# A change to a kernel

A Trainium2 kernel in Tile. Each change is traced through the code before it is run; then its result is given, and at the end why.

## The inputs

From the reference program:

~~~python
D_MODEL = 1024
BATCH = 1
SEQ = 512
DEPTH = 1
CTX_LEN = 256
GRID_W = 64
N_MOD = 6
ADA_SCALE = 0.5
LN_EPS = 1e-5
DN_ALPHA = (2 * DEPTH) ** 0.25
DN_BETA = (8 * DEPTH) ** -0.25
SSD_HEADS = 8
SSD_HEAD_DIM = 64
SSD_INNER = SSD_HEADS * SSD_HEAD_DIM
SSD_GROUPS = 2
SSD_STATE = 128
SSD_CONV = 3
SSD_CHUNK = 128
SSD_XBC = SSD_INNER + 2 * SSD_GROUPS * SSD_STATE
RWKV_HEADS = 4
RWKV_HEAD_DIM = 64
RWKV_WIDTH = RWKV_HEADS * RWKV_HEAD_DIM
RWKV_DECAY_LORA = 64
RWKV_ICLR_LORA = 64
RWKV_GATE_LORA = 128
RWKV_COLS = 3 * RWKV_WIDTH + 2 * RWKV_DECAY_LORA + 2 * RWKV_ICLR_LORA + RWKV_GATE_LORA
RWKV_LNX_EPS = 64e-5
GLA_HEADS = 4
GLA_KEY_DIM = 32
GLA_VAL_DIM = 64
GLA_K_WIDTH = GLA_HEADS * GLA_KEY_DIM
GLA_V_WIDTH = GLA_HEADS * GLA_VAL_DIM
GLA_GATE_LORA = 16
GLA_GATE_NORMALIZER = 16.0
GLA_CHUNK = 16
MIX_WIDTH = SSD_INNER + RWKV_WIDTH + GLA_V_WIDTH
N_EXPERTS = 64
TOP_K = 8
N_GROUPS = 8
TOPK_GROUPS = 4
EXPERT_DIM = 256
SHARED_DIM = 256
ROUTED_SCALE = 2.5
def setup_inputs(seed=0):
    out = dict(first_inputs(seed))
    for name, value in second_inputs(seed + 1).items():
        if name != "x":
            out[name + "_2"] = value
    return out
def setup_inputs(seed=0):
    import zlib
    import numpy as np
    out = dict(_drawn_inputs(seed))
    spreads = {}
    factors = {'ssd_conv_b': 3.512,
     'ssd_d': 3.195,
     'rwkv_w2': 3.695,
     'rwkv_a0': 6.4,
     'rwkv_kk': 2.67,
     'rwkv_lnx_w': 3.084,
     'rwkv_lnx_b': 4.662,
     'gla_norm_w': 2.88,
     'g_subln_2': 3.53,
     'g_ffn_2': 2.874,
     'g_final_2': 2.796}
    for name, (base, spread) in spreads.items():
        noise = np.random.default_rng([zlib.crc32(name.encode()), seed]).standard_normal(out[name].shape)
        drawn = base * np.exp(spread * noise) if base else spread * noise
        out[name] = jnp.asarray(drawn.astype(out[name].dtype))
    for name, factor in factors.items():
        out[name] = (out[name] * factor).astype(out[name].dtype)
    return out
~~~

## The kernel

This version passes the check below. Parts that the changes do not touch are left out, as marked.

~~~python
import math
from collections import deque
from contextlib import ExitStack
import numpy as np
import concourse.bacc as bacc
import concourse.bass as bass
import concourse.tile as tile
from concourse import mybir
from concourse._compat import with_exitstack
from concourse.bass_utils import run_bass_kernel_spmd
F32 = mybir.dt.float32
F32R = mybir.dt.float32r
# ... lines 13 to 16 left out
OP = mybir.AluOpType
# ... lines 18 to 20 left out
P = 128
D = 1024
KT = D // P
T = 512
TC = 256
TA = T + TC
NT = T // P
# ... lines 28 to 36 left out
class Kernel:
    def __init__(self, ctx, tc, I, out, dbg=None):
        self.ctx, self.tc, self.nc, self.I, self.out = ctx, tc, tc.nc, I, out
        self.dbg = dbg
        self.nacc = 4
    def dump(self, name, ap):
        if self.dbg is not None:
            self.dbg(self.nc, name, ap)
    def pool(self, name, bufs=1, space=None, ctx=None, side=None):
        kw = {"space": space} if space is not None else {}
        if side is not None:
            kw["side"] = side
        if space != DRAM:
            kw["reuse_waits"] = "tile"
        return (ctx or self.ctx).enter_context(self.tc.tile_pool(name=name, bufs=bufs, **kw))
    def acc(self, name):
        return self.ps.tile([P, 512], F32, tag="acc", name=name, bufs=self.nacc)
    def sm(self, name):
        return self.ps.tile([P, 512], F32, tag="sm", name=name, bufs=4)
    def split(self, h, l, src):
        nc = self.nc
        nc.scalar.copy(h, src)
        nc.vector.tensor_tensor(l, src, h.bitcast(F32), OP.subtract)
    def mm3(self, out, ah, al, bh, bl, start, stop):
        mm = self.nc.tensor.matmul
        mm(out, ah, bh, start=start, stop=False)
        mm(out, ah, bl, start=False, stop=False)
        mm(out, al, bh, start=False, stop=stop)
    def rstd(self, out, var, scale, eps):
        nc = self.nc
        p, n = var.shape[0], var.free_size()
        nc.vector.tensor_scalar(out, var, scale, eps, OP.mult, OP.add)
        nc.gpsimd.tensor_tensor(out, out, self.mhalf[:p, :n], OP.pow)
    def ln_stats(self, pool, x, eps, tag):
        nc = self.nc
        st = pool.tile([P, 2, 6], F32, tag=tag + "st", name=tag + "st")
        mv = pool.tile([P, 2], F32, tag=tag + "mv", name=tag + "mv")
        for g in range(2):
            nc.vector.bn_stats(st[:, g, :], x[:, g * 512:(g + 1) * 512])
        nc.vector.bn_aggr(mv, st)
        rs = pool.tile([P, 1], F32, tag=tag + "rs", name=tag + "rs")
        self.rstd(rs, mv[:, 1:2], 1.0, eps)
        return mv[:, 0:1], rs
    def consts(self):
        nc = self.nc
        cp = self.cp = self.pool("const")
        c = cp.tile([P, CONST_COLS], F32, name="cst")
        nc.sync.dma_start(c, self.I["consts"])
        o = 0
        for name, n in CONSTS:
            setattr(self, name, c[:, o:o + n])
            o += n
        self.identb = cp.tile([P, P], BF16, name="identb")
        nc.vector.tensor_copy(self.identb, self.ident)
        self.identr = cp.tile([P, P], F32R, name="identr")
        nc.vector.tensor_copy(self.identr, self.ident)
        self.cs = cp.tile([P, 2, 8], F32, name="cs")
        self.x = cp.tile([P, NT, D], F32, name="x")
    def mixer_consts(self, ctx):
        nc = self.nc
        cm = self.pool("mconst", ctx=ctx)
        self.pcol = cm.tile([P, NPC], F32, name="pcol")
        nc.sync.dma_start(self.pcol, self.I["pcol"])
        nc.scalar.activation(self.cs.rearrange("p a k -> p (a k)"), self.pcol[:, 0:16], AF.Silu)
        c = cm.tile([P, MCONST_COLS], F32, name="mcst")
        o = 0
        for name, n in MCONSTS:
            setattr(self, name, c[:, o:o + n])
            o += n
        self.mask64 = [self.mask_f, self.mask_b]
        self.prow = cm.tile([P, NPR], F32, name="prow")
        self.lev = cm.tile([P, 2, 2, P], mybir.dt.uint8, name="lev")
        self.sc1 = cm.tile([P, 2, 8], F32, name="sc1")
        self.sh1 = cm.tile([P, 2, 8], F32, name="sh1")
        def rest(pool):
            nc.sync.dma_start(c, self.I["mconsts"])
            nc.sync.dma_start(self.prow, self.I["prow"].to_broadcast([P, NPR]))
            lf = pool.tile([P, 2 * 2 * P], F32, name="levf", bufs=1)
            nc.sync.dma_start(lf, self.I["levels"])
            nc.gpsimd.tensor_copy(self.lev.rearrange("p a b c -> p (a b c)"), lf)
        return rest
    def ada_load(self, n, w):
# ... lines 119 to 138 stand in the diff
                nc.tensor.matmul(pc[:, j * 2:j * 2 + 2], m[:, j * P:(j + 1) * P], self.ident[:2, :2], start=True, stop=True)
            pv = pc[:, :8].rearrange("p (j r) -> p r j", r=2)
            ks = slice(n % 2 * 4, n % 2 * 4 + 4)
            if n < 2:
                nc.vector.tensor_copy(self.sh1[:, :, ks], pv)
            else:
                nc.vector.tensor_scalar(self.sc1[:, :, ks], pv, 1.0, None, OP.add)
    def ada_rest(self, chunks, w):
        nc = self.nc
        for n in chunks:
            m = self.ada_chunk(n, *self.ada_load(n, w), 1)
            which, half = n // 2, n % 2
            if which == 4:
                nc.vector.tensor_scalar(m, m, 1.0, None, OP.add)
            nc.sync.dma_start(self.mods[which - 2:which - 1, half * 512:half * 512 + 512], m)
    def make_u(self, rest, prep, each):
        nc, I = self.nc, self.I
        V, G = nc.vector, nc.gpsimd
        up = self.up
        self.uh = up.tile([P, KT, TA], F32R, name="uh")
        self.ul = up.tile([P, KT, TA], F32R, name="ul")
        with ExitStack() as cx:
            lp = self.pool("lnp", bufs=2, ctx=cx, side="right")
            l1 = self.pool("lnp1", ctx=cx, side="right")
# ... lines 163 to 201 stand in the diff
        n = sum(n for _, n in W_IN[i:i + 1])
        if pool:
            raw = pool.tile([P, KT * n], F32, name=name + "r", bufs=1)
        else:
            raw = self.x.rearrange("p a n -> p (a n)")[:, i % 2 * 1920:][:, :KT * n]
        nc.sync.dma_start(raw, self.I["w_in1_pack"][:, o:o + KT * n])
        h = self.wp.tile([P, KT, 272], F32R, tag="wh", name=name + "h")[:, :, :n]
        l = self.wp.tile([P, KT, 272], F32R, tag="wl", name=name + "l")[:, :, :n]
        self.split(h, l, raw.rearrange("p (k n) -> p k n", k=KT))
        return h, l
    def feat(self, w, j, n, name, x_only):
        h, l = w
        px = self.acc(name + "x")
        res = [px[:n, :T]]
        for k in range(KT):
            self.mm3(px[:n, :T], h[:, k, j:j + n], l[:, k, j:j + n], self.uh[:, k, TC:], self.ul[:, k, TC:],
                     k == 0, k == KT - 1)
        if not x_only:
            pc = self.acc(name + "c")
            for k in range(KT):
                self.mm3(pc[:n, :TC], h[:, k, j:j + n], l[:, k, j:j + n], self.uh[:, k, :TC], self.ul[:, k, :TC],
                         k == 0, k == KT - 1)
            res.append(pc[:n, :TC])
        return res
    def toks(self, w, j, n, t, name, out=None):
        h, l = w
        pm = self.acc(name)[:, :n] if out is None else out
        s = slice(t * P, (t + 1) * P)
        for k in range(KT):
            self.mm3(pm, self.uh[:, k, s], self.ul[:, k, s], h[:, k, j:j + n], l[:, k, j:j + n], k == 0, k == KT - 1)
        return pm
    def project(self, cx, cs, rest):
        nc, I = self.nc, self.I
        mx = self.mx
        pc = self.pcol
        self.omx = mx.tile([P, 9], F32, name="omx")
        self.omc = mx.tile([P, 9], F32, name="omc")
        mu = [pc[:, PC["mu"] + s * 9:PC["mu"] + s * 9 + 9] for s in range(4)]
        self.mu = mu
        nc.vector.tensor_tensor(self.omc, mu[0], mu[1], OP.add)
        nc.vector.tensor_tensor(self.omx, mu[2], mu[3], OP.add)
        nc.vector.tensor_tensor(self.omx, self.omx, self.omc, OP.add)
        for o in (self.omc, self.omx):
            nc.vector.tensor_scalar(o, o, -1.0, 1.0, OP.mult, OP.add)
        self.kT = mx.tile([P, 2, TA], F32, name="kT")
        self.rT = mx.tile([P, 2, T], F32, name="rT")
        self.twT = mx.tile([P, TA], F32, name="twT")
# ... lines 249 to 256 stand in the diff
            (h, l), ps = first
            for m in range(2):
                j = slice(m * P, m * P + P)
                for pm, ts in zip(ps[m], (slice(TC, TA), slice(0, TC))):
                    self.mm3(pm[:, :ts.stop - ts.start], h[:, k, j], l[:, k, j], self.uh[:, k, ts], self.ul[:, k, ts], k == 0, k == KT - 1)
        self.make_u(rest, prep, each)
        ms = self.ms = self.pool("ms", ctx=cs, side="right")
        for m in range(2):
            self.shift(self.kT[:, m], [first[1][m][0], first[1][m][1][:, :TC]], 2 + m)
        w = self.wgran(1, "wwd")
        self.shift(self.twT, self.feat(w, 0, P, "pwd", False), 6)
        nc.scalar.activation(self.twT, self.twT, AF.Tanh)
        self.shift(self.adT, self.feat(w, P, P, "pad", False), 7)
        with ExitStack() as cx:
            vp = self.pool("vp", ctx=cx)
            w = self.wgran(2, "wv")
            vT = vp.tile([P, 2, TA], F32, name="vT")
            for m in range(2):
                self.shift(vT[:, m], self.feat(w, m * P, P, f"pv{m}", False), 4 + m)
            self.to_tok(self.v_tok, [vT[:, 0], vT[:, 1]], NTA)
        w = self.wgran(3, "wr")
        for m in range(2):
            self.shift(self.rT[:, m], self.feat(w, m * P, P, f"pr{m}", True), m)
        self.gdr = mx.tile([P, T], F32, name="gdr")
        self.gqT = ms.tile([P, T], F32, name="gqT")
        w = self.wgran(4, "wgd")
        self.shift(self.gdr, self.feat(w, 0, P, "pgd", True), 8)
        nc.scalar.activation(self.gdr, self.gdr, AF.Tanh, scale=0.5)
        nc.vector.tensor_scalar(self.gdr, self.gdr, 0.5, 0.5, OP.mult, OP.add)
        p = self.feat(w, P, P, "pgq", True)
        nc.scalar.activation(self.gqT, p[0], AF.Copy, scale=32 ** -0.5)
        self.xs_tok = ms.tile([P, NTA, 512], F32, name="xs_tok")
        self.b_tok = ms.tile([P, NTA, 256], F32, name="b_tok")
        self.bmT = ms.tile([P, 2, TA], F32, name="bmT")
        self.cmT = ms.tile([P, 2, T], F32, name="cmT")
        with ExitStack() as cx:
            xp = self.pool("xp", bufs=2, ctx=cx)
            for g in range(4):
                w = self.wgran(5 + g, f"wx{g}")
                xsT = None
                for m in range(2):
                    j = g * 2 + m
                    if g < 2:
                        if m == 0:
                            xsT = xp.tile([P, 2, TA], F32, tag="xsT", name=f"xsT{g}", bufs=1)
                        dst = xsT[:, m]
                    else:
                        dst = self.bmT[:, m] if g == 2 else self.cmT[:, m]
                    self.conv(xp, dst, self.feat(w, m * P, P, f"px{j}", g == 3), j)
                if g < 2:
                    self.to_tok(self.xs_tok[:, :, g * 256:g * 256 + 256], [xsT[:, 0], xsT[:, 1]], NTA)
                elif g == 2:
                    self.to_tok(self.b_tok, [self.bmT[:, 0], self.bmT[:, 1]], NTA)
        self.dtt = ms.tile([P, NTA, 16], F32, name="dtt")
        self.zs = ms.tile([P, NT, 512], F32, name="zs")
        self.gv = ms.tile([P, NTA, 256], F32, name="gv")
        self.ogs = ms.tile([P, NT, 256], F32, name="ogs")
        self.gkT = ms.tile([P, TA], F32, name="gkT")
        self.gdT = ms.tile([32, TA], F32, name="gdT")
        w = self.wgran(9, "wgv")
        for t in range(NTA):
            p = self.toks(w, 0, 272, t, f"pgv{t}")
            nc.scalar.copy(self.gv[:, t], p[:, :256])
            nc.vector.tensor_tensor(self.dtt[:, t], p[:, 256:272], self.prow[:, PR["dt_bias"]:PR["dt_bias"] + 16], OP.add)
        w = self.wgran(10, "wgk")
        p = self.feat(w, 0, P, "pgk", False)
        nc.scalar.copy(self.gkT[:, TC:], p[0])
        nc.scalar.copy(self.gkT[:, :TC], p[1])
        p = self.feat(w, P, 32, "pgdd", False)
        nc.scalar.copy(self.gdT[:, TC:], p[0])
        nc.scalar.copy(self.gdT[:, :TC], p[1])
        for g in range(2):
            w = self.wgran(11 + g, f"wz{g}")
            for t in range(NT):
                nc.scalar.activation(self.zs[:, t, g * 256:g * 256 + 256], self.toks(w, 0, 256, t + 2, f"pz{g}{t}"), AF.Silu)
        w = self.wgran(13, "wog")
        for t in range(NT):
            nc.scalar.activation(self.ogs[:, t], self.toks(w, 0, 256, t + 2, f"pog{t}"), AF.Silu)
    def shift(self, dst, p, j):
        nc = self.nc
# ... lines 337 to 340 left out
        nc.scalar.activation(dx, x, AF.Copy, scale=self.omx[:, j:j + 1])
# ... lines 342 to 346 left out
        if len(p) > 1:
            c, dc = p[1], dst[:, :TC]
            nc.scalar.activation(dc, c, AF.Copy, scale=self.omc[:, j:j + 1])
            stt(dc[:, 1:], c[:, :TC - 1], m[0], dc[:, 1:], OP.mult, OP.add)
            stt(dc[:, :TC - 1], c[:, 1:], m[1], dc[:, :TC - 1], OP.mult, OP.add)
    def conv(self, pool, dst, p, j):
# ... lines 353 to 357 left out
        for (x, o, n) in ((p[0], TC, T), (p[1], 0, TC)) if both else ((p[0], TC, T),):
            y = dst[:, o:o + n] if both else dst
            nc.scalar.activation(y, x, AF.Identity, bias=b, scale=w[1])
# ... lines 361 to 363 left out
    def to_tok(self, dst, feats, n):
        nc = self.nc
        for t in range(0, n, 2):
            pt = self.sm("tt")
            for a in range(2):
                for m in range(2):
                    nc.tensor.transpose(pt[:, (a * 2 + m) * P:(a * 2 + m + 1) * P],
                                        feats[m][:, (t + a) * P:(t + a + 1) * P], self.ident)
            nc.vector.tensor_copy(dst[:, t:t + 2, :], pt.rearrange("p (a c) -> p a c", a=2))
    def ssd(self):
        nc = self.nc
        V, G = nc.vector, nc.gpsimd
        FWD, BWD = [0, 1, 2, 3, 4, 5], [1, 0, 5, 4, 3, 2]
        with ExitStack() as cx:
# ... lines 378 to 382 left out
            nc.scalar.activation(tmp, tmp, AF.Exp, scale=-1.0)
            nc.scalar.activation(tmp, tmp, AF.Ln, bias=1.0)
# ... lines 385 to 388 left out
            pa = self.sm("acs")
# ... lines 390 to 393 left out
            pb = self.sm("tot")
# ... lines 395 to 398 left out
            V.tensor_tensor(dend, tot, acs, OP.subtract)
# ... lines 400 to 403 left out
            for d, order in ((0, FWD), (1, BWD)):
                prev = None
                for n, t in enumerate(order):
# ... lines 407 to 412 left out
                    ph = self.sm(f"st{d}{t}")
# ... lines 414 to 418 left out
                    if prev is None:
                        nc.scalar.copy(H, p3)
# ... lines 421 to 424 left out
            for t in range(2, NTA):
                xt = t - 2
                ts_, xs_ = slice(t * P, (t + 1) * P), slice(xt * P, (xt + 1) * P)
                pcb = self.sm(f"cb{t}")[:, :256].rearrange("p (g l) -> p g l", g=2)
                for g in range(2):
                    nc.tensor.matmul(pcb[:, g], self.bmT[:, g, ts_], self.cmT[:, g, xs_], start=True, stop=True)
                sc, xdt = [], []
                for d, tri in ((0, self.triu), (1, self.tril)):
# ... lines 433 to 438 left out
                    S = s2.tile([P, 8, P], F32, tag=f"sc{d}", name=f"sc{d}{t}")
                    for g in range(2):
                        pl = self.sm(f"seg{t}{d}{g}").rearrange("p (h l) -> p h l", l=P)
# ... lines 442 to 445 left out
                        V.tensor_tensor(Sg, pl, bc(acs[:, t, d * 8 + g * 4:d * 8 + g * 4 + 4], P), OP.subtract)
# ... lines 447 to 449 left out
                    sc.append(S)
                py = self.sm(f"y{t}").rearrange("p (h v) -> p h v", v=64)
                for h in range(8):
                    for d in range(2):
                        nc.tensor.matmul(py[:, h], sc[d][:, h], xdt[d][:, h], start=(d == 0), stop=(d == 1))
# ... lines 455 to 458 left out
                for d in range(2):
                    po = self.sm(f"yo{t}{d}")
# ... lines 461 to 485 left out
    def cums(self, pool, src, d, tag):
        nc = self.nc
        L = pool.tile([P, TA], F32, tag=tag + "L", name=tag + "L")
        E = pool.tile([P, TA], F32, tag=tag + "E", name=tag + "E")
# ... lines 490 to 493 left out
        if d == 0:
            nc.gpsimd.tensor_tensor(E, L, src, OP.subtract)
        else:
            E3 = E.rearrange("p (c t) -> p c t", t=64)
            nc.gpsimd.tensor_tensor(E3, bc(tot, 64), L3, OP.subtract)
            nc.gpsimd.tensor_tensor(L, E, src, OP.add)
        return L, E, tot
    def gla(self):
        nc = self.nc
        V, G = nc.vector, nc.gpsimd
        FWD, BWD = [0, 1, 2, 3, 4, 5], [1, 0, 5, 4, 3, 2]
        with ExitStack() as cx:
# ... lines 506 to 517 left out
            for d, order in ((0, FWD), (1, BWD)):
# ... lines 519 to 521 left out
                for o, n in ((0, TC), (TC, T)):
                    pg = self.sm(f"pg{d}{o}")[:, :n]
# ... lines 524 to 526 left out
                nc.scalar.activation(ab, ab, AF.Exp, scale=-1.0)
                nc.scalar.activation(ab, ab, AF.Ln, bias=1.0)
                V.scalar_tensor_tensor(g, g, 0.0, ab, OP.min, OP.subtract)
# ... lines 530 to 532 left out
                nc.scalar.activation(dc, tot, AF.Exp, scale=1 / 16.0)
# ... lines 534 to 538 left out
                V.tensor_tensor(a3, L3, bc(mid, 64), OP.subtract)
# ... lines 540 to 543 left out
                nc.scalar.activation(ex[:, TC:], arg[:, TC:], AF.Exp, scale=-1 / 16.0)
                V.tensor_tensor(kc, ex[:, TC:], self.gkT[:, TC:], OP.mult)
                nc.scalar.activation(qx, arg[:, TC:], AF.Exp, scale=1 / 16.0)
                V.tensor_tensor(qx, qx, self.gqT, OP.mult)
                qq = gp.tile([P, T], F32, tag=f"qq{d}", name=f"qq{d}")
                nc.scalar.activation(qq, L[:, TC:], AF.Exp, scale=1 / 16.0)
                V.tensor_tensor(qq, qq, self.gqT, OP.mult)
                ke = gp.tile([P, TA], F32, tag="gt", bufs=4, name=f"gke{d}")
                V.tensor_tensor(ke.rearrange("p (c t) -> p c t", t=64), bc(tot, 64), L3, OP.subtract)
                nc.scalar.activation(ke, ke, AF.Exp, scale=1 / 16.0)
# ... lines 554 to 556 left out
                for t in order:
                    pt = self.sm(f"gkt{d}{t}")[:, :P]
                    nc.tensor.transpose(pt, ke[:, t * P:(t + 1) * P], self.ident)
                    kt = g2.tile([P, P], F32, tag="gkt", name=f"gkts{d}{t}")
                    nc.scalar.copy(kt, pt)
                    st = g2.tile([P, 2, 256], F32, tag="gst", name=f"gsts{d}{t}")
                    for c in ((0, 1) if d == 0 else (1, 0)):
                        ps = self.sm(f"gst{d}{t}{c}")[:, :256]
# ... lines 565 to 574 left out
            for t in range(2, NTA):
                xt = t - 2
                po = self.sm(f"go{t}")[:, :256].rearrange("p (h v) -> p h v", v=64)
                sc = []
                for d in range(2):
# ... lines 580 to 583 left out
                    pl = self.sm(f"gsc{t}{d}").rearrange("p (h i) -> p h i", i=P)
# ... lines 585 to 587 left out
                    sc.append(S)
                for h in range(4):
                    for d in range(2):
                        nc.tensor.matmul(po[:, h], sc[d][:, h], self.gv[:, t, h * 64:h * 64 + 64], start=(d == 0), stop=(d == 1))
                pi = self.sm(f"gi{t}")[:, :256]
# ... lines 593 to 597 left out
                nc.scalar.copy(o, pi)
# ... lines 599 to 602 left out
    def rwkv(self):
        nc, I = self.nc, self.I
        V, G = nc.vector, nc.gpsimd
        ORDER = ([0, 1, 2, 3, 4, 5], [1, 0, 5, 4, 3, 2])
        pc = self.pcol
        with ExitStack() as cx:
# ... lines 609 to 622 left out
            for d in range(2):
                z = {k: rp.tile(sh, F32, name=f"{k}{d}") for k, sh in
# ... lines 625 to 630 left out
            for m in range(2):
# ... lines 632 to 635 left out
                for o, n in ((0, TC), (TC, T)):
                    pn = self.sm(f"nrm{m}{o}")[:, :n]
# ... lines 638 to 653 left out
            for d in range(2):
                for j in range(2):
                    nc.sync.dma_start(self.rows(self.tsc[d][j]), self.rz[d]["GG"].rearrange("p a b i -> p (a b) i"))
# ... lines 657 to 670 left out
    def rwkv_first(self, d, t, n):
        nc = self.nc
        V, G = nc.vector, nc.gpsimd
# ... lines 674 to 678 left out
        for X, O, sg_ in ((Q, QA, -1.0), (K, KA, 1.0)):
# ... lines 680 to 687 left out
            if sg_ < 0:
                nc.sync.dma_start(self.rows(self.nsc[d][n % 2]), QA[:, 0])
# ... lines 690 to 695 left out
    def rows(scr):
# ... lines 697 to 700 left out
        V, G = nc.vector, nc.gpsimd
# ... lines 702 to 715 left out
    def rwkv_prep(self, d, t):
        nc = self.nc
        V, G = nc.vector, nc.gpsimd
# ... lines 719 to 723 left out
        sh = [P, 2, P]
        tile_ = lambda tag, bufs=None: r2.tile(sh, F32, tag=f"{tag}{d}", name=f"{tag}{d}{t}", **({"bufs": bufs} if bufs else {}))
# ... lines 726 to 731 left out
        for w in range(2):
            for m in range(2):
                j = w * 4 + d * 2 + m
                nc.scalar.activation(sa[:, w, m], pw[:, w, m], AF.Tanh, bias=self.bh[:, j:j + 1], scale=0.5)
# ... lines 736 to 739 left out
        L, E = tile_("L", 1), tile_("E", 1)
# ... lines 741 to 743 left out
        if d == 0:
            G.tensor_tensor(E, L, sg, OP.subtract)
        else:
            G.tensor_tensor(ch(E), bc(tot, 64), ch(L), OP.subtract)
            G.tensor_tensor(L, E, sg, OP.add)
        dC = r2.tile([P, 2, 2], F32, tag=f"dC{d}", name=f"dC{d}{t}", bufs=3)
        nc.scalar.activation(dC, tot, AF.Exp, scale=-EC)
        ex = tile_("ex", 1)
        nc.scalar.activation(ex, L, AF.Exp, scale=EC)
# ... lines 753 to 769 left out
        nc.scalar.activation(E, E, AF.Exp, scale=-EC)
        V.tensor_tensor(Pf, E, self.kk[:, :, ts_], OP.mult)
        if isx:
            nc.scalar.activation(L, L, AF.Exp, scale=-EC)
            V.tensor_tensor(Rf, L, self.rT[:, :, xs_], OP.mult)
        return Q, K, PR, dC
    def rps(self, d, name):
        return self.acc(name) if d else self.sm(name)
    def rwkv_step(self, d, t, n, ready, S):
        nc = self.nc
        V, G = nc.vector, nc.gpsimd
# ... lines 781 to 783 left out
        ps = lambda name: self.rps(d, f"{name}{d}{t}")
# ... lines 785 to 788 left out
        new = lambda tag, sh, bufs=1: r2.tile(sh, F32, tag=f"{tag}{d}", name=f"{tag}{d}{t}", bufs=bufs)
# ... lines 790 to 793 left out
        nc.sync.dma_start(Vt, self.rows(self.tsc[d][n % 2]))
        pt = heads(ps("T0"))
        for h in range(4):
            nc.tensor.transpose(pt[:, h], Vt[:, h], self.ident)
        nc.scalar.copy(Tm, pt)
        for l in range(4, 6):
# ... lines 800 to 803 left out
            nc.scalar.copy(W, pw)
# ... lines 805 to 824 left out
        for m in range(2):
            for a_ in range(2):
                nc.tensor.transpose(p1[:, a_, m], qk[:, a_, m], self.ident)
            nc.tensor.transpose(p2[:, m], Pf[:, m], self.ident)
        hv = lambda ap: ap.rearrange("p m (h k) -> p (m h) k", h=2)
        nc.scalar.copy(PZ[:, :, 0], hv(p2))
        nc.scalar.copy(qt, hv(p1[:, 0]))
        nc.scalar.copy(kt, hv(p1[:, 1]))
# ... lines 833 to 836 left out
        nc.scalar.copy(PZ[:, :, 1], pz)
# ... lines 838 to 841 left out
        nc.scalar.copy(XZ.rearrange("p h a k -> p h (a k)"), px)
        pmg = [ps(f"pm{c}").rearrange("p (a m k) -> p a m k", a=4, m=2) for c in range(2)]
        for h in range(2):
            hs = slice(h * 64, h * 64 + 64)
            for m in range(2):
                j = 2 * m + h
                for c in range(2):
                    cs = slice(c * 64, c * 64 + 64)
                    pm, pg = pmg[c][hs, 0, m], pmg[c][hs, 1, m]
                    nc.tensor.matmul(pm, XZ[cs, j, 0], qt[cs, j], start=True, stop=True)
                    nc.tensor.matmul(pg, kt[cs, j], v4[cs, j], start=True, stop=False)
                    nc.tensor.matmul(pg, qt[cs, j], XZ[cs, j, 1], start=False, stop=True)
            for c in range(2):
                nc.scalar.copy(MT[hs, :, c, hs], pmg[c][hs, 0])
                nc.scalar.copy(GG[hs, :, c, hs], pmg[c][hs, 1])
        if isx:
            py = ps("py")[:, :256].rearrange("p (m i) -> p m i", m=2)
# ... lines 859 to 872 left out
            else:
                nc.scalar.copy(ya, p0f)
# ... lines 875 to 890 left out
    def rwkv_out(self, xt, y, ks, g2w, r2):
        nc = self.nc
        V, G = nc.vector, nc.gpsimd
        self.dump(f"yr{xt}", y)
        xs_ = slice(xt * P, (xt + 1) * P)
        pg = self.sm(f"gate{xt}")[:, :256]
# ... lines 897 to 901 left out
        pb = self.sm(f"bonp{xt}")[:, :4]
# ... lines 903 to 914 left out
        for h in range(4):
            V.tensor_scalar(y4[:, h], y4[:, h], mv[:, h, 0:1], rs[:, h:h + 1], OP.subtract, OP.mult)
# ... lines 917 to 922 left out
    def transpose_split(self, h, l, srcs):
# ... lines 924 to 927 left out
        for k0 in range(0, KT, per):
            pt = self.sm("tsp")
            for k in range(k0, k0 + per):
                for j, x in enumerate(srcs):
                    nc.tensor.transpose(pt[:, (k - k0) * w + j * P:(k - k0) * w + (j + 1) * P], x[:, k * P:(k + 1) * P], self.ident)
            pv = pt[:, :per * w].rearrange("p (k t) -> p k t", k=per)
# ... lines 934 to 938 left out
    def normalize(self, pool, dst, src, tag):
        V = self.nc.vector
# ... lines 941 to 943 left out
        self.nc.scalar.activation(dst, src, AF.Identity, bias=nb, scale=rs)
# ... lines 945 to 954 left out
    def load(self, src, name):
        raw = self.granule("r", F32, src.shape[-1], name)
        self.nc.sync.dma_start(raw, src)
        return raw, name
    def parts(self, loaded):
        raw, name = loaded
# ... lines 961 to 963 left out
    def gran(self, src, name):
        return self.parts(self.load(src, name))
    def mix_out(self, cx, shared, begin):
        nc, I = self.nc, self.I
        V, G = nc.vector, nc.gpsimd
# ... lines 969 to 971 left out
        load = lambda g: self.load(I["w_out1_pack"][:, g * 2048:(g + 1) * 2048], f"wo{g}")
        w = [load(0), load(1)]
        yT = [[hp.tile([P, KT, P], F32R, tag=f"T{i}{t}", name=f"y{i}{t}") for i in range(2)] for t in range(NT)]
        for t in range(NT):
            self.transpose_split(yT[t][0], yT[t][1], [self.ymix[:, t]])
            w[t] = self.parts(w[t])
            if t < 2:
                w.append(load(t + 2))
# ... lines 980 to 991 left out
        def out(t, *gs_):
            for g in gs_:
                gs = slice(g * 256, g * 256 + 256)
                pm = self.acc(f"wo{g}{t}")[:, :256]
                for k in range(KT):
                    c = slice(k * 256, k * 256 + 256)
                    self.mm3(pm, yT[t][0][:, k], yT[t][1][:, k], w[g][0][:, c], w[g][1][:, c], k == 0, k == KT - 1)
                tm = r2.tile([P, 256], F32, tag="mt", name=f"mt{g}{t}")
                V.tensor_tensor(tm, pm, g1b[:, gs], OP.mult)
# ... lines 1001 to 1012 left out
        def turn(t):
            self.hT[t] = [hp.tile([P, KT, P], F32R, tag=f"T{i}{t}", name=f"h{i}{t}") for i in range(2)]
            self.transpose_split(self.hT[t][0], self.hT[t][1], [hs[t]])
            self.route(t, r2, rb, rh, rl)
# ... lines 1017 to 1023 left out
        turn(0)
        norm(1)
        out(3, 1, 2, 3)
        turn(1)
        norm(2)
        shared(0)
        turn(2)
        norm(3)
        shared(1)
        turn(3)
# ... lines 1034 to 1036 left out
    def route(self, t, r2, rb, rh, rl):
        V = self.nc.vector
        E = 64
        pm = self.sm(f"rt{t}")[:, :E]
        for k in range(KT):
            self.mm3(pm, self.hT[t][0][:, k], self.hT[t][1][:, k], rh[:, k], rl[:, k], k == 0, k == KT - 1)
        s = r2.tile([P, E], F32, tag="s", name=f"s{t}")
        sel = r2.tile([P, E], F32, tag="sel", name=f"sel{t}")
        self.nc.scalar.activation(s, pm, AF.Sigmoid)
# ... lines 1046 to 1067 left out
        pp = self.sm(f"pl{t}")[:, :E]
# ... lines 1069 to 1073 left out
        sm = r2.tile([P, 1], F32, tag="sm", name=f"sum{t}")
        V.tensor_tensor(wts, s, mask, OP.mult)
        V.tensor_reduce(sm, wts, AX.X, OP.add)
        V.reciprocal(sm, sm)
        V.tensor_scalar(wts, wts, sm, 2.5, OP.mult, OP.mult)
        for i in range(1, 4):
            part = self.tok[:, t, :, i]
            V.tensor_copy(part, wts)
            if i < 3:
                V.tensor_tensor(wts, wts, part, OP.subtract)
    def select(self, pool, dst, wt, places, toks, name):
        nc = self.nc
        ps = self.sm(name)[:, :4]
# ... lines 1087 to 1095 left out
    def hidden(self, name, gr, ep, xh, xl):
        nc = self.nc
        pg = self.acc(name + "gu")
# ... lines 1099 to 1105 left out
    def down(self, name, g2, ep, hid, put):
        nc = self.nc
        h2, l2 = [g.rearrange("p (k n) -> p k n", k=2) for g in g2]
        pt = self.sm(name + "ht")[:, :256].rearrange("p (k t) -> p k t", k=2)
        for k in range(2):
            nc.tensor.transpose(pt[:, k], hid[:, k * P:(k + 1) * P], self.ident)
        th = ep.tile([P, 2, P], F32R, tag="th", name=name + "th")
        tl = ep.tile([P, 2, P], F32R, tag="tl", name=name + "tl")
        self.split(th, tl, pt)
        for half in range(2):
            py = self.acc(name + f"y{half}")
# ... lines 1117 to 1120 left out
    def moe(self):
        nc, I = self.nc, self.I
        V, G = nc.vector, nc.gpsimd
        E, NJ = 64, 3
        self.hrows = self.dram.tile([T, D], F32, name="hrows")
        self.yrows = self.dram.tile([T, D], F32, name="yrows")
        with ExitStack() as cx:
# ... lines 1128 to 1138 left out
            with ExitStack() as c2:
                self.grans(self.pool("ew", ctx=c2), 2, 5)
                es = self.pool("es", bufs=2, ctx=c2)
# ... lines 1142 to 1162 left out
                def putter(name, end, scale=None):
                    yo = []
                    def put(half, py):
# ... lines 1166 to 1168 left out
                        if scale is None:
                            nc.scalar.copy(o, py)
                        else:
                            nc.scalar.activation(o, py, AF.Copy, scale=scale)
# ... lines 1173 to 1176 left out
                with ExitStack() as c3:
                    sh = []
                    def shared(t):
                        if t is None:
                            w = src(I["sh_pack"])
                            sh.extend(self.gran(w[i], f"shg{i}") for i in range(2))
                            sh.append(self.load(w[2], "shg2"))
                            return
                        if t == 0:
                            sh[2] = self.parts(sh[2])
                        job(f"sh{t}", sh, self.hT[t],
                            putter(f"sh{t}", lambda y: nc.sync.dma_start(self.yrows[t * P:(t + 1) * P, :], y)))
                    self.mix_out(c3, shared, begin)
                self.grans(self.pool("ew2", ctx=c2), 4, 0, False)
                ep = self.ep = self.pool("ea", bufs=2, ctx=c2)
# ... lines 1192 to 1221 left out
    def select_job(self, pool, dst, wt, oe, ob, name):
        V = self.nc.vector
        E = 64
# ... lines 1225 to 1240 left out
        nc, I = self.nc, self.I
        V, G = nc.vector, nc.gpsimd
# ... lines 1243 to 1258 left out
    def overflow_lists(self, rp, nj):
        nc = self.nc
        V = nc.vector
        NO = 32
        pc = self.sm("cnt")[:, :64]
# ... lines 1264 to 1279 left out
        V.tensor_tensor(self.ob, self.iota[:, :NO], self.ob, OP.subtract)
        V.tensor_scalar(self.ob, self.ob, 1.0, None, OP.add)
    def overflow(self, sp, j0):
        nc, I = self.nc, self.I
        V, G = nc.vector, nc.gpsimd
# ... lines 1285 to 1287 left out
        with self.tc.For_i(0, n):
            with ExitStack() as cx:
# ... lines 1290 to 1314 left out
                def put(half, py):
                    nc.scalar.activation(yo[:, half * 512:half * 512 + 512], py, AF.Copy, scale=wt)
# ... lines 1317 to 1324 left out
    def norm_T(self, pool, gcol, name, jt, pt_):
        nc = self.nc
        V = nc.vector
        h = pool.tile([P, KT, T], F32R, tag="uh", name=name + "h")
        l = pool.tile([P, KT, T], F32R, tag="ul", name=name + "l")
        def tile_(t):
# ... lines 1331 to 1338 left out
            V.tensor_scalar(dg, self.ident, ss[:, :1], None, OP.mult)
            for k0 in range(0, KT, 4):
                pt = self.pst(*pt_, f"{name}p{t}{k0}").rearrange("p (k t) -> p k t", k=4)
                for k in range(4):
                    nc.tensor.matmul(pt[:, k], self.x[:, t, (k0 + k) * P:(k0 + k + 1) * P], dg, start=True, stop=True)
                for k in range(4):
                    g = gcol[:, k0 + k:k0 + k + 1]
                    hv, lv = h[:, k0 + k, ts_], l[:, k0 + k, ts_]
                    nc.scalar.activation(hv, pt[:, k], AF.Copy, scale=g)
                    V.scalar_tensor_tensor(lv, pt[:, k], g, hv.bitcast(F32), OP.mult, OP.subtract)
        return h, l, tile_
    def rope(self, dst, src, cs, sn, heads, half):
        V = self.nc.vector
# ... lines 1352 to 1355 left out
        sh = [P, heads, half]
        for a in range(2):
            V.tensor_tensor(t[:, :, a], s4[:, :, 1 - a], sn[:, a].unsqueeze(1).to_broadcast(sh), OP.mult)
            V.tensor_tensor(d4[:, :, a], s4[:, :, a], cs.unsqueeze(1).to_broadcast(sh), OP.mult)
# ... lines 1360 to 1362 left out
    def block2(self, start):
        nc, I = self.nc, self.I
        with ExitStack() as cx:
# ... lines 1366 to 1371 left out
            norm = lambda l: self.norm_T(self.u, cols[:, l * 16:l * 16 + 8], f"nm{l}", ("po", 1), ("acc", 3))
# ... lines 1373 to 1375 left out
            for l in range(2):
                with ExitStack() as c2:
                    mh, ml = self.mixer2(l, c2, *nm[:2])
                with ExitStack() as c2:
                    up = self.pool(f"uf{l}", ctx=c2)
                    nf = self.norm_T(up, cols[:, l * 16 + 8:l * 16 + 16], f"nf{l}", ("lg", 2), ("pt", 2))
                    self.out2(l, mh, ml, nf[2])
                    self.dump(f"xm{l}", self.x)
                    if l == 0:
                        nm = norm(1)
                        self.ffn(l, c2, *nf[:2], nm[2])
                    else:
                        self.ffn(l, c2, *nf[:2], self.final(c2))
                self.dump(f"xf{l}", self.x)
    def pst(self, tag, bufs, name):
        return self.ps.tile([P, 512], F32, tag=tag, name=name, bufs=bufs)
    def mixer2(self, l, cx, uh, ul):
        nc, I = self.nc, self.I
        V, G = nc.vector, nc.gpsimd
        at = self.pool(f"at{l}", ctx=cx)
# ... lines 1396 to 1418 left out
        V.tensor_tensor(nlam, lm[:, 1:2], lm[:, 0:1], OP.subtract)
        V.tensor_scalar(nlam, nlam, lam_init, None, OP.subtract)
# ... lines 1421 to 1428 left out
        def indexer():
            w = self.wx if l == 0 else self.idx_weights(l)
            for t in range(NT):
                ts_ = slice(t * P, (t + 1) * P)
                pm = self.acc(f"pi{t}")[:, :296]
                for k in range(KT):
                    c = slice(k % 4 * 296, k % 4 * 296 + 296)
                    self.mm3(pm, uh[:, k, ts_], ul[:, k, ts_], w[k // 4][0][:, c], w[k // 4][1][:, c], k == 0, k == KT - 1)
                r = w2.tile([P, 288], F32, tag="ri", name=f"ri{t}")
                self.rope(r, pm[:, :288], csi[:, t], sni[:, t], 9, 16)
                nc.scalar.activation(iw[:, t], pm[:, 288:296], AF.Copy, scale=1 / 16.0)
                st = w2.tile([P, 9, 3, 32], F32R, tag="rs", name=f"rs{t}", bufs=1)
                r3 = r.rearrange("p (h d) -> p h d", h=9)
                nc.scalar.copy(st[:, :, 0], r3)
                V.tensor_tensor(st[:, :8, 1], r3[:, :8], st[:, :8, 0].bitcast(F32), OP.subtract)
                G.tensor_copy(st[:, :8, 2], st[:, :8, 0])
                G.tensor_copy(st[:, 8, 1], st[:, 8, 0])
                V.tensor_tensor(st[:, 8, 2], r3[:, 8], st[:, 8, 0].bitcast(F32), OP.subtract)
                def turn(t=t, st=st, ts_=ts_):
                    for j0, n in ((0, 4), (4, 4), (8, 1)):
                        pt = self.pst("pt", 2, "iT").bitcast(F32R)[:96, :n * P].rearrange("p (m q) -> p m q", m=n)
                        for m in range(n):
                            nc.tensor.transpose(pt[:, m], st[:, j0 + m].rearrange("p a d -> p (a d)"), self.identr)
                        if n == 4:
                            nc.scalar.copy(iqT[:, j0:j0 + 4, ts_], pt)
                        else:
                            nc.scalar.copy(ikT[:, ts_], pt[:, 0])
                catch_up()
                late.append(turn)
        def project(what, half):
# ... lines 1459 to 1461 left out
            for t in range(NT):
                ts_ = slice(t * P, (t + 1) * P)
                pm = self.acc(f"pj{what}{t}")[:, :256]
                for k in range(KT):
                    c = slice(k * 256, k * 256 + 256)
                    self.mm3(pm, uh[:, k, ts_], ul[:, k, ts_], wh[:, c], wl[:, c], k == 0, k == KT - 1)
                if what[0] == "v":
                    nc.scalar.copy(dst[:, t, half * 256:half * 256 + 256], pm)
# ... lines 1470 to 1472 left out
                self.rope(r, pm, cs[:, t], sn[:, t], 4, 32)
                def turn(r=r, ts_=ts_):
                    pt = self.pst("pt", 2, "hT")[:, :256].rearrange("p (m q) -> p m q", m=2)
                    for m in range(2):
                        nc.tensor.transpose(pt[:, m], r[:, m * P:(m + 1) * P], self.ident)
                    nc.scalar.copy(dst[:, half * 2:half * 2 + 2, ts_], pt)
                catch_up()
                late.append(turn)
        Mb = [None] * NT
        sc = [None] * NT
        def score(b):
            n = (b + 1) * P
            bs = slice(b * P, (b + 1) * P)
            sc[b] = s = at.tile([P, T], F32, tag="sc", bufs=3, name=f"sc{b}")[:, :n]
# ... lines 1487 to 1497 left out
        def rounds(b, r0, r1):
            s = sc[b]
# ... lines 1500 to 1520 left out
        def pv(out, p, v, c0, w, b):
            n = b + 1
            pt = self.pst("pt", 2, "pT")[:, :n * P].rearrange("p (s q) -> p s q", s=n)
            for s in range(n):
                nc.tensor.transpose(pt[:, s], p[:, s * P:(s + 1) * P], self.ident)
            st = w2.tile([P, NT, P], F32, tag="pTs", name="pTs")[:, :n]
            nc.scalar.copy(st, pt)
            for s in range(n):
                nc.tensor.matmul(out, st[:, s], v[:, s, c0:c0 + w], start=(s == 0), stop=(s == n - 1))
        def attend(b):
            po = self.pst("po", 1, f"oA{b}").rearrange("p (h d) -> p h d", h=8)
            rA = w2.tile([P, 8], F32, tag="rA", name=f"rA{b}")
            for h in range(8):
                pl, lg, mxv = logits(qA, kA, b, h, f"lA{b}{h}", Mb[b])
                nc.scalar.activation(lg, pl, AF.Exp, bias=mxv, scale=0.125, accum_out=rA[:, h:h + 1])
# ... lines 1536 to 1538 left out
        def differ(b, mh, ml):
            bs = slice(b * P, (b + 1) * P)
            po = self.pst("po", 1, f"oB{b}").rearrange("p (h d) -> p h d", h=4)
            for h in range(4):
                ps_ = []
                rB = w2.tile([P, 2], F32, tag="rB", name=f"rB{b}{h}")
                for c in range(2):
                    pl, lg, mxv = logits(qB, kB, b, 2 * h + c, f"lB{b}{h}{c}")
                    nc.scalar.activation(lg, pl, AF.Exp, bias=mxv, scale=0.125, accum_out=rB[:, c:c + 1])
# ... lines 1548 to 1561 left out
            for k0, src in ((0, mixA[:, b]), (4, ob)):
                pt = self.pst("pt", 2, "mT").rearrange("p (k t) -> p k t", k=4)
                for k in range(4):
                    nc.tensor.transpose(pt[:, k], src[:, k * P:(k + 1) * P], self.ident)
                self.split(mh[:, k0:k0 + 4, bs], ml[:, k0:k0 + 4, bs], pt)
# ... lines 1567 to 1596 left out
        mh = self.u.tile([P, KT, T], F32R, tag="uh", name=f"mh{l}")
        ml = self.u.tile([P, KT, T], F32R, tag="ul", name=f"ml{l}")
# ... lines 1599 to 1603 left out
    def out2(self, l, mh, ml, done):
        w = [None] * 4
        for g, t in [(g, t) for g in (0, 1) for t in range(NT)] + [(g, t) for t in range(NT) for g in (2, 3)]:
# ... lines 1607 to 1610 left out
            pm = self.acc(f"wo{t}")[:, :256]
            for k in range(KT):
                c = slice(k * 256, k * 256 + 256)
                self.mm3(pm, mh[:, k, ts_], ml[:, k, ts_], w[g][0][:, c], w[g][1][:, c], k == 0, k == KT - 1)
            self.nc.vector.tensor_tensor(self.x[:, t, gs_], self.x[:, t, gs_], pm, OP.add)
            if g == 3:
                done(t)
    def ffn(self, l, cx, uh, ul, done):
        nc, I = self.nc, self.I
        V = nc.vector
# ... lines 1621 to 1623 left out
        for grp in range(2):
# ... lines 1625 to 1627 left out
            for f in range(0, NF, 2):
# ... lines 1629 to 1632 left out
                for j in range(nf):
                    ps = []
                    for nm, (wh, wl) in (("g", wg), ("u", wu)):
                        pm = self.acc(f"ff{nm}")
                        for hs in (slice(0, 256), slice(256, 512)) if grp + f == 0 else (slice(0, T),):
                            for k in range(KT):
                                c = slice((j * 8 + k) * P, (j * 8 + k + 1) * P)
                                self.mm3(pm[:, hs], wh[:, c], wl[:, c], uh[:, k, hs], ul[:, k, hs], k == 0, k == KT - 1)
                        ps.append(pm)
# ... lines 1642 to 1645 left out
            for half in range(2):
                hs_ = slice(half * 512, half * 512 + 512)
                pd = [self.pst(tag, bufs, f"dn{t}") for t, (tag, bufs) in enumerate((("lg", 2), ("lg", 2), ("pt", 2), ("pt", 2)))]
# ... lines 1649 to 1671 left out
        nc, I = self.nc, self.I
# ... lines 1673 to 1680 left out
    def mixer(self, c1):
        rest = self.mixer_consts(c1)
        self.mx = self.pool("mx", ctx=c1)
        with ExitStack() as cs:
# ... lines 1685 to 1687 left out
            with ExitStack() as cx:
                aw = self.pool("adaw2", ctx=cx)
                self.mods = self.dram.tile([4, D], F32, name="mods")
                self.ssd()
                self.ada_rest(range(4, 8), aw)
                self.gla()
                self.ada_rest(range(8, 12), aw)
# ... lines 1695 to 1708 left out
W_IN = [([(o, n) for o, n in c], sum(n for _, n in c)) for c in
# ... lines 1710 to 1723 left out
CONSTS = [("ident", P), ("ones", P), ("mhalf", 32), ("lowrow", P), ("negrow", 64), ("triu", P), ("iota", P), ("iota1", P), ("iotap", 1),
          ("tokf", NT), ("endf", P + 4)]
MCONSTS = [("tril", P), ("blk1", P), ("mask_f", 256), ("mask_b", 256), ("reset", TA), ("hmask", 256), ("eye16", 256)]
CONST_COLS = sum(n for _, n in CONSTS)
MCONST_COLS = sum(n for _, n in MCONSTS)
def const_arrays():
    i = np.arange(P)
    r, q = i[:, None], i[None, :]
    same = r // 64 == q // 64
    full = lambda v, n: np.broadcast_to(v, (P, n))
    v = {"ident": r == q, "ones": full(1.0, P), "mhalf": full(-0.5, 32), "lowrow": full(q < 64, P), "negrow": full(NEG, 64),
# ... lines 1735 to 1739 left out
    return [np.concatenate([np.asarray(v[k], np.float32) for k, _ in g], axis=1) for g in (CONSTS, MCONSTS)]
# ... lines 1741 to 1751 left out
def pack(inputs):
# ... lines 1753 to 1756 left out
    rows = {"dt_bias": g["ssd_dt_bias"], "a_log": g["ssd_a_log"], "ssd_d": g["ssd_d"], "ssd_norm": g["ssd_norm_w"],
            "lnx_w": g["rwkv_lnx_w"], "lnx_b": g["rwkv_lnx_b"], "gla_norm": g["gla_norm_w"]}
    pcol = np.concatenate([cols[k] for k, _ in PCOLS], axis=1)
    prow = np.concatenate([rows[k].reshape(1, -1) for k, _ in PROWS], axis=1)
# ... lines 1761 to 1791 left out
def layout(d):
# ... lines 1793 to 1799 left out
    a["w_in1_pack"] = np.ascontiguousarray(np.concatenate([cols(cs) for cs, _ in W_IN], axis=1))
# ... lines 1801 to 1805 left out
def kernel(**inputs):
    d = {k: np.asarray(v) for k, v in inputs.items()}
    nc = bacc.Bacc("TRN2", target_bir_lowering=False, num_devices=1)
    arrays, I = {}, {}
    for name, a in layout(d).items():
        arrays[f"in_{name}_dram"] = a
        I[name] = nc.dram_tensor(f"in_{name}_dram", a.shape, mybir.dt.from_np(a.dtype), kind="ExternalInput").ap()
# ... lines 1813 to 1817 left out
~~~

## The check

Each version is built for the chip and then run in the instruction-level simulator with its race detector on. The run must end, and the outputs must be finite and agree with the reference within bounds. A version can fail by a data race, a semaphore race, a deadlock, NaN or inf, wrong values, a read of memory that it has not written, or a refusal by the build. The simulator fills memory that was never written with NaN and refuses most reads of bytes that still belong to an earlier tile. Tile gives a tile its slot at its first write; tiles of one tag take their slots in the order in which the code first writes them, while other ready work may be reordered; a deadlock over slots is found when the kernel is built.

## Change 1, to the kernel above

~~~diff
--- before.py
+++ after.py
@@ -119,20 +119,20 @@
         nc = self.nc
         wt = w.tile([P, KT, 512], F32, tag="w", name=f"adaw{n}")
         nc.sync.dma_start(wt, self.I["ada_w"][0].rearrange("(k p) n -> p k n", p=P)[:, :, n * 512:(n + 1) * 512])
-        m = w.tile([2, 512], F32, tag="m", name=f"adam{n}", bufs=1)
+        m = w.tile([2, 512], F32, tag="m", name=f"adam{n}")
         nc.sync.dma_start(m, self.I["ada_b"][:, n * 512:(n + 1) * 512].to_broadcast([2, 512]))
         return wt, m
     def ada_chunk(self, n, wt, m, rows):
         nc = self.nc
-        pm = self.acc(f"adap{n}")
+        pm = (self.sm if rows == 2 else self.acc)(f"adap{n}")
         for k in range(KT):
             nc.tensor.matmul(pm[:rows], self.cs[:, :rows, k], wt[:, k, :], start=(k == 0), stop=(k == KT - 1))
         m = m[:rows]
         nc.vector.tensor_tensor(m, m, pm[:rows], OP.add)
         return m
-    def ada_first(self, loaded):
-        nc = self.nc
-        for n in (0, 2, 1, 3):
+    def ada_first(self, loaded, chunks):
+        nc = self.nc
+        for n in chunks:
             m = self.ada_chunk(n, *loaded[n], 2)
             pc = self.sm(f"adac{n}")
             for j in range(4):
@@ -163,39 +163,41 @@
             lns = [l1.tile([P, D], F32, name=f"lny{t}") for t in range(2)] + [self.x[:, t] for t in range(NT)]
             ada = {}
             with ExitStack() as c2:
-                aw = self.pool("adaw", bufs=4, ctx=c2)
+                aw = self.pool("adaw", bufs=2, ctx=c2)
                 def load(*ts):
                     for t in ts:
                         src = I["ctx"][0, t * P:(t + 1) * P, :] if t < 2 else I["x"][0, (t - 2) * P:(t - 1) * P, :]
                         nc.sync.dma_start(lns[t], src)
                 ada[0] = self.ada_load(0, aw)
                 ada[2] = self.ada_load(2, aw)
-                load(2, 3, 4, 5)
+                load(2, 3, 4, 5, 0, 1)
+                prep(lp)
                 ada[1] = self.ada_load(1, aw)
                 ada[3] = self.ada_load(3, aw)
-                load(0, 1)
                 for t in (2, 3, 4, 5, 0, 1):
                     mu, rs = self.ln_stats(lp, lns[t], LN_EPS, "ln")
                     V.tensor_scalar(lns[t], lns[t], mu, rs, OP.subtract, OP.mult)
-                self.ada_first(ada)
-            prep(lp)
+                def turn(k):
+                    for (t0, n, r) in ((2, 4, 0), (0, 2, 1)):
+                        pt = self.sm(f"ut{k}_{t0}")
+                        for j in range(n):
+                            nc.tensor.transpose(pt[:, j * P:(j + 1) * P], lns[t0 + j][:, k * P:(k + 1) * P], self.ident)
+                        w = n * P
+                        uf = lp.tile([P, 512], F32, tag="uf", name=f"uf{k}_{t0}", bufs=4)[:, :w]
+                        sc, sh = self.sc1[:, r, k:k + 1], self.sh1[:, r, k:k + 1]
+                        if n == 4:
+                            V.tensor_scalar(uf, pt[:, :w], sc, sh, OP.mult, OP.add)
+                        else:
+                            nc.scalar.activation(uf, pt[:, :w], AF.Identity, bias=sh, scale=sc)
+                        h, l = self.uh[:, k, t0 * P:t0 * P + w], self.ul[:, k, t0 * P:t0 * P + w]
+                        nc.scalar.copy(h, uf)
+                        (G if n == 2 else V).tensor_tensor(l, uf, h.bitcast(F32), OP.subtract)
+                    each(k)
+                for c in range(2):
+                    self.ada_first(ada, (c, c + 2))
+                    for k in range(4 * c, 4 * c + 4):
+                        turn(k)
             rest(lp)
-            for k in range(KT):
-                for (t0, n, r) in ((2, 4, 0), (0, 2, 1)):
-                    pt = self.sm(f"ut{k}_{t0}")
-                    for j in range(n):
-                        nc.tensor.transpose(pt[:, j * P:(j + 1) * P], lns[t0 + j][:, k * P:(k + 1) * P], self.ident)
-                    w = n * P
-                    uf = lp.tile([P, 512], F32, tag="uf", name=f"uf{k}_{t0}", bufs=4)[:, :w]
-                    sc, sh = self.sc1[:, r, k:k + 1], self.sh1[:, r, k:k + 1]
-                    if n == 4:
-                        V.tensor_scalar(uf, pt[:, :w], sc, sh, OP.mult, OP.add)
-                    else:
-                        nc.scalar.activation(uf, pt[:, :w], AF.Identity, bias=sh, scale=sc)
-                    h, l = self.uh[:, k, t0 * P:t0 * P + w], self.ul[:, k, t0 * P:t0 * P + w]
-                    nc.scalar.copy(h, uf)
-                    (G if n == 2 else V).tensor_tensor(l, uf, h.bitcast(F32), OP.subtract)
-                each(k)
     def wgran(self, i, name, pool=None):
         nc = self.nc
         o = sum(n for _, n in W_IN[:i]) * KT
@@ -249,8 +251,8 @@
         self.adT = mx.tile([P, TA], F32, name="adT")
         self.v_tok = mx.tile([P, NTA, 256], F32, name="v_tok")
         first = []
+        self.wp = self.pool("wp", bufs=2, ctx=cx)
         def prep(pool):
-            self.wp = self.pool("wp", bufs=2, ctx=cx)
             first.append(self.wgran(0, "wk", pool))
             first.append([(self.acc(f"pk{m}x"), self.acc(f"pk{m}c")) for m in range(2)])
         def each(k):
~~~

### Trace

1. Hunks in order.
 - `ada_load`: `m` loses `bufs=1` and takes its pool's count.
 - `ada_chunk`: `pm` comes from PSUM tag "sm" when `rows == 2`, else "acc".
 - `ada_first`: takes `chunks` instead of the fixed (0, 2, 1, 3).
 - `make_u`: `adaw` goes from 4 to 2 bufs; context loads come earlier; `prep(lp)` moves in front of `ada_load(1)`; the transpose loop becomes `turn(k)`, run in two halves inside `c2`; `rest(lp)` follows all turns.
 - `project`: pool "wp" opens before `prep` is defined, on the same `cx`.

2. `m` tiles. In `make_u` the pool has 2 bufs, so m0 and m2 take the two slots, m1 takes m0's after release and m3 takes m2's. In `ada_rest` the pool is `self.pool("adaw2", ctx=cx)` with the default of 1, so nothing changes there.

3. Weight slots. The load order is 0, 2, 1, 3 and the use order is (0, 2) then (1, 3). wt0 and wt2 fill both slots. The DMA of wt1 must wait for `ada_chunk(0)`'s eight matmuls, and m1 must wait for the four small matmuls reading m0. Could that be a cycle on the sync queue, with something chunk 0 needs placed behind the waiting DMA?
 - Chunk 0 reads wt0, m0, `self.cs` (Silu of `pcol`) and `ident`. All are loaded earlier.
 - Turns 0 to 3 read `lns[0..5]`, loaded by `load(2, 3, 4, 5, 0, 1)` in front of `ada_load(1)`.
 - `each(0)` reads `wkr` through the split. Its DMA is issued in `prep(lp)`, also in front.
 - Behind wt1 stand m1, wt3, m3 and, later, `rest`'s loads. wt3 needs chunk 2 done, which reads wt2, m2, `self.cs` and `ident`, all loaded earlier.
 No edge leads back. Nothing that chunk 0 needs is placed behind the waiting DMA.

4. PSUM tag "acc", 4 slots. `prep` names pk0x, pk0c, pk1x and pk1c; a slot is given at first write, in `each(0)`. All four then stay held until the `shift` calls after `make_u`. Does anything else want "acc" in between? Chunks 1 and 3 come after `turn(3)`, while all four are held. With "acc" for their `pm` that would be a cycle, but `(self.sm if rows == 2 else self.acc)` with the literal `2` in `ada_first` selects "sm". `ada_rest` passes 1 and runs after `project`, when those four are gone. Closed.

5. PSUM tag "sm", 4 slots. The order is adap0, adac0, adap2, adac2, then ut0_2, ut0_0, and so on to ut3_0, then adap1, adac1, adap3, adac3, then ut4_2 onward. adap1 takes the slot of an older ut tile, freed when its `uf` is written. `uf` has 4 slots, freed by `scalar.copy(h, uf)` and the subtraction, neither of which waits on chunk 1. At most adap and adac are live together in a chunk, so every wait points backward.

6. Accumulation flags. The pk groups remain open from k = 0 to k = 7 while chunks 1 and 3 and the transposes run `start=True` matmuls. The Trainium skill's PSUM page says `first_mm` clears bits across the whole 2 KiB bank in the written quadrants. Each `[P, 512]` F32 tile is exactly 2048 bytes, one bank, and live tiles do not share banks, so the clears in "sm" banks cannot touch the pk banks. Within `pm[:rows]` there is one group of 8 matmuls with start at k = 0. In `pc` each pair of columns is a single complete matmul, so nothing accumulates there. Closed.

7. Modulation columns. Is each half's scale and shift written before its turns?
 - c = 0: chunk 0 has n < 2 and `ks` = 0:4, so it writes `sh1[:, :, 0:4]`; chunk 2 has 2 % 2 * 4 = 0 and writes `sc1[:, :, 0:4]`. Turns 0 to 3 read columns 0 to 3.
 - c = 1: chunk 1 writes `sh1[:, :, 4:8]` and chunk 3 writes `sc1[:, :, 4:8]`. Turn 4 reads column 4, turn 7 reads column 7.
 Both values of r are covered by `[:, :, ks]`. `load` returns nothing and the dictionary holds all of 0 to 3. A turn reads nothing from the other half.

8. Normalised rows. The LN loop runs over t = 2, 3, 4, 5, 0, 1 before the first turn, in place. `wkr` is a tile of `lp`, since `wgran` gets `pool`, so the granule does not overwrite `self.x`, which backs `lns[2..5]`. Later granules do use `self.x`, but they are written after `make_u` and ordered behind the transposes that read it.

9. `rest` after the turns. It writes `mcst`, `prow` and `lev`. Turns and `each` read `ident` (in `CONSTS`), `sc1`, `sh1`, `uh`, `ul` and the wk tiles; `rstd` reads `mhalf`, also in `CONSTS`. `mu` and `omx` come from `pcol`, loaded in `mixer_consts`. The first printed reader of `prow` is at granule 9. No read has moved ahead of its write.

10. Pool "wp". The name is set before `make_u` calls `prep`, and the argument `cx` is rebound only later. `adaw` opens above it on the same side and closes first, so the stack order holds. They now coexist, which asks for space in bytes per partition.
 - wp: 8 × 272 × 4 = 8704, times 2 bufs, times 2 tags = 34816.
 - adaw now: 2 × 16384 + 2 × 2048 = 36864; before: 4 × 16384 + 2048 = 67584.
 - Together now 71680, against a former peak of 67584: growth of 4096.

11. Is there room for 4096 bytes? The printed parts:
 - const: 1001 columns give 4004, plus 256, 512, 64 and 16384, about 21250.
 - mconst: `mcst` 2048 columns = 8192, `lev` 512, `sc1` and `sh1` 128, plus `pcol` and `prow`, whose widths are left out; a range of 5000 to 7800 is plausible. About 13800 to 16600.
 - mx: kT 6144, rT 4096, twT and adT 6144, v_tok 6144, gdr 2048, small ones: about 24700.
 - uh and ul: 49152. lnp1: 8192. lnp: wkr 8192, uf 8192, levf 2048 and stats: about 18700.
 - adaw and wp: 71680.
 The total is about 207500 to 210300. The usable size on the skill's SBUF page is about 208 KiB, 212992. The margin is 2.5 to 5.5 KiB, positive but thin.

12. Could a further large tile such as `ymix` (16384 if F32 on chip) also be live here? With the former 67584, the sum was already about 203400 to 206200; adding 16384 would give at least 219800, above 212992, in a version that builds. So no tile of that size can be live here. A smaller unseen one in the omitted mixer lines remains possible. A later stage checks the scale: const, mconst, mx, uh/ul, wp, the ms tiles (about 55700) and `xsT` (6144) come to about 205600 or more, so the layout is already used near this level.

13. Operands. The new `pm` is read by VectorE as the only PSUM input, with `m` in SBUF. GpSimd's subtraction in `turn` reads `uf` and `h`, both SBUF. `turn` has the old loop body unchanged, and `each(k)` still runs once per k in ascending order, so start at k = 0 and stop at k = 7 stay right. `lp` outlives `c2`, so `uf` remains valid.

14. Weighing. The riskiest new access is the DMA of wt1 into wt0's slot ahead of turns 0 to 3; it is closed because chunk 0 reads only wt0, m0, `self.cs` and `ident`, all loaded earlier. The "acc" cycle is closed by the `rows == 2` choice. The remaining doubt is the 4096 bytes of growth against widths not printed, which would show as a build refusal. The forecast is a pass.

Verdict before the run: it passes the check (chance of passing: 84 in 100).

### Result

The version passed the check.

## Why change 1 passed

A near version deadlocked:

~~~text
DeadlockException: Deadlock detected!
Tile adap1_346 (needed by I-347, InstMatmult from kernel.py::129) is waiting for a slot of tag 'acc' of pool 'ps' (bufs=4); all of that tag's slots are held by pk0c_137, pk0x_136, pk1c_139, pk1x_138.
If the tiles on a line above must be live at the same time, raise bufs= for their tag or give some of them another tag.
  line 1816, in kernel: with tile.TileContext(nc) as tc:
~~~

From that version to this one:

~~~diff
--- before.py
+++ after.py
@@ -125,5 +125,5 @@
     def ada_chunk(self, n, wt, m, rows):
         nc = self.nc
-        pm = self.acc(f"adap{n}")
+        pm = (self.sm if rows == 2 else self.acc)(f"adap{n}")
         for k in range(KT):
             nc.tensor.matmul(pm[:rows], self.cs[:, :rows, k], wt[:, k, :], start=(k == 0), stop=(k == KT - 1))
~~~

The weakest place is the PSUM slot for chunks 1 and 3. `turn(0)` to `turn(3)` run `each(k)`, which first writes `pk0x`, `pk0c`, `pk1x` and `pk1c`. These fill all four "acc" slots (`self.nacc = 4`). They are released only by the `self.shift` calls after `make_u`, once the k = 7 matmuls are done.

Those matmuls need `turn(7)`, which reads column 7 of `sc1` and `sh1`. `ada_first(ada, (1, 3))` writes that column from chunks 1 and 3. An "acc" tile for `adap1` would therefore wait for tiles that wait for `adap1`.

The line `pm = (self.sm if rows == 2 else self.acc)(f"adap{n}")` breaks the cycle. "sm" tiles are released by `tensor_tensor(m, m, pm[:rows], OP.add)`, the `sh1`/`sc1` writes and the `uf` writes, and none of these needs a later chunk.

The near version differs only in that line. Its message names `adap1_346` waiting on tag 'acc', held by exactly `pk0c_137, pk0x_136, pk1c_139, pk1x_138`. In the kernel before the change "acc" was safe, because `self.ada_first(ada)` finished before the first `each(k)`. The rule comes from the message and from Tile giving slots at first write.

On a chip. No chip run of this version is shown, and a pass in the simulator leaves that open.

The trace in hindsight. Step 4 decided it: it named the four held `pk` tiles, the cycle that "acc" would make, and the `rows == 2` choice, which the near version's message confirms. Step 3's finding that no edge leads back and step 5's backward "sm" waits also hold, and the result settles both for the build. Recounting step 10 gives 34816 + 36864 = 71680 against 67584, a growth of 4096 bytes. Steps 11 and 12 rested on guessed widths for `pcol` and `prow` and on omitted mixer lines. The pass settles that the kernel fits, but not the size of the margin.

To carry over. When a prologue is interleaved with a loop whose PSUM accumulators stay open across all its trips, count the tag's slots at each prologue tile's first write. Check that its slot holders can finish without the result it produces.
